# A change to a kernel

A Trainium2 kernel in raw Bass. Each change is traced through the code before it is run; then its result is given, and at the end why.

## The inputs

From the reference program:

~~~python
D_MODEL = 1024
BATCH = 1
SEQ = 128
DEPTH = 2
DEC_BATCH = 1
DEC_SEQ = 256
PAST_LEN = 128
GRID_W = 64
EPS = 1e-6
NEG_BIG = -1e30
ATTN_QBLK = 128
A_HEADS = 4
A_DIM = 32
ROPE_BASE = 10000.0
B_HEADS = 4
B_DK = 64
B_DV = 64
B_CHUNK = 32
C_HEADS = 4
C_DIM = 64
NA_WIN_H = 8
NA_WIN_W = 16
NA_QW = 16
NA_KW = NA_QW + NA_WIN_W
D_GROUPS = 4
D_GROUP_DIM = 64
A_W = A_HEADS * 2 * A_DIM
B_KW = B_HEADS * B_DK
B_VW = B_HEADS * B_DV
C_W = C_HEADS * C_DIM
D_W = D_GROUPS * D_GROUP_DIM
MIX_W = A_W + B_VW + C_W + D_W
PROJ_SPLITS = (A_W, A_W, A_W, B_KW, B_KW, B_KW, B_VW, B_VW, C_W, C_W, C_W, D_W)
PROJ_W = 3 * A_W + 3 * B_KW + 2 * B_VW + 3 * C_W + D_W
N_EXPERTS = 16
N_GROUPS = 4
TOP_K = 2
D_EXPERT = 512
kernel_name = "hybrid_dit_prefix_step"
_drawn_inputs = setup_inputs
def setup_inputs(seed: int = 0) -> dict:
    key = jax.random.key(seed)
    ks = jax.random.split(key, 26)
    f32 = jnp.float32
    nrm = lambda k, shape, s: jax.random.normal(k, shape, f32) * s
    return {
        "x_prompt": nrm(ks[0], (BATCH, SEQ, D_MODEL), 1.0),
        "x_sample": nrm(ks[1], (DEC_BATCH, DEC_SEQ, D_MODEL), 1.0),
        "cache_diff_k": nrm(ks[2], (DEC_BATCH, DEPTH, A_HEADS, PAST_LEN, 2 * A_DIM), 1.0),
        "cache_diff_v": nrm(ks[3], (DEC_BATCH, DEPTH, A_HEADS, PAST_LEN, 2 * A_DIM), 1.0),
        "cache_na_k": nrm(ks[4], (DEC_BATCH, DEPTH, C_HEADS, PAST_LEN, C_DIM), 1.0),
        "cache_na_v": nrm(ks[5], (DEC_BATCH, DEPTH, C_HEADS, PAST_LEN, C_DIM), 1.0),
        "state_hgrn": nrm(ks[6], (DEC_BATCH, DEPTH, 2, B_HEADS, B_DK, B_DV), 0.5),
        "c": nrm(ks[7], (DEC_BATCH, D_MODEL), 1.0),
        "c_ctx": nrm(ks[8], (D_MODEL,), 1.0),
        "norm1_g": 1.0 + nrm(ks[9], (DEPTH, D_MODEL), 0.05),
        "norm2_g": 1.0 + nrm(ks[10], (DEPTH, D_MODEL), 0.05),
        "ada_w": nrm(ks[11], (DEPTH, D_MODEL, 6 * D_MODEL), 0.5 * D_MODEL ** -0.5),
        "ada_b": nrm(ks[12], (DEPTH, 6 * D_MODEL), 0.02),
        "w_in": nrm(ks[13], (DEPTH, D_MODEL, PROJ_W), D_MODEL ** -0.5),
        "w_out": nrm(ks[14], (DEPTH, MIX_W, D_MODEL), MIX_W ** -0.5),
        "diff_lambda": nrm(ks[15], (DEPTH, 4, A_DIM), 0.1),
        "diff_subln_g": 1.0 + nrm(ks[16], (DEPTH, 2 * A_DIM), 0.05),
        "hgrn_lb_logits": nrm(ks[17], (DEPTH, 2, B_KW), 0.5),
        "hgrn_norm_g": 1.0 + nrm(ks[18], (DEPTH, B_DV), 0.05),
        "na_rpb": nrm(ks[19], (DEPTH, C_HEADS, 2 * NA_WIN_H - 1, 2 * NA_WIN_W - 1), 0.5),
        "router_w": nrm(ks[20], (D_MODEL, N_EXPERTS), D_MODEL ** -0.5),
        "router_b": nrm(ks[21], (N_EXPERTS,), 0.01),
        "moe_w_gate": nrm(ks[22], (DEPTH, N_EXPERTS, D_MODEL, D_EXPERT), D_MODEL ** -0.5),
        "moe_w_up": nrm(ks[23], (DEPTH, N_EXPERTS, D_MODEL, D_EXPERT), D_MODEL ** -0.5),
        "moe_w_down": nrm(ks[24], (DEPTH, N_EXPERTS, D_EXPERT, D_MODEL), D_EXPERT ** -0.5),
        "final_norm_g": 1.0 + nrm(ks[25], (D_MODEL,), 0.05),
    }
def setup_inputs(seed=0):
    import zlib
    import numpy as np
    out = dict(_drawn_inputs(seed))
    spreads = {}
    factors = {'state_hgrn': 8.0, 'hgrn_norm_g': 4.049}
    for name, (base, spread) in spreads.items():
        noise = np.random.default_rng([zlib.crc32(name.encode()), seed]).standard_normal(out[name].shape)
        drawn = base * np.exp(spread * noise) if base else spread * noise
        out[name] = __import__('jax').numpy.asarray(drawn.astype(out[name].dtype))
    for name, factor in factors.items():
        out[name] = (out[name] * factor).astype(out[name].dtype)
    return out
~~~

## The kernel

This version passes the check below. Parts that the changes do not touch are left out, as marked.

~~~python
import math
from contextlib import ExitStack
import numpy as np
import concourse.bass as bass
from concourse import mybir
F32 = mybir.dt.float32
U32 = mybir.dt.uint32
ALU = mybir.AluOpType
ACT = mybir.ActivationFunctionType
AX = mybir.AxisListType.X
P = 128
D = 1024
# ... lines 13 to 23 left out
BANKS = 8
SLOTS = 4
ESLOTS = 6
BLK = 4096
LEVELS = [64, 32, 16, 8, 4, 2, 1]
NLEV = len(LEVELS)
GRAM = NLEV + 1
DCOLS = 2 * NLEV * P + 4 * P + 2
TINY = 2.0 ** -60
RPB_H, RPB_W = 15, 31
RPER = 2 * GRID_W - 1
ADA_FIRST = [0, 1, 2, 3]
ADA_REST = list(range(4, 12))
WIN_ORDER = [2, 0, 1, 3, 4, 5]
EXP_PER_BODY = 4
CAP = 96
SMALL = 64
FIXED = 2
CAPS = [CAP, CAP, SMALL, CAP] + [SMALL, CAP, SMALL, CAP] * 2 + [SMALL] * 4
RANKS = NE - FIXED
NLARGE = CAPS[FIXED:].count(CAP)
RANK_OF = [CAPS[FIXED:at].count(CAPS[at]) + (0 if CAPS[at] == CAP else NLARGE) for at in range(FIXED, NE)]
MAXOV = 9
QT = 32
NOWHERE = 1 << 20
EMPTY = 1024
EJOBS = ["xt0", "xt1", "zt", "a", "dn0", "dn1", "u"]
NBODY = NE // EXP_PER_BODY
LATE = 2
PE_PICKS = [(2, 1)]
assert sorted(RANK_OF) == list(range(RANKS)) and RANK_OF[-LATE:] == list(range(RANKS - LATE, RANKS))
LARGE_ONLY = ("u", "dn1")
def uses_before(kind, e):
    if kind == "gate_rows":
        return sum(1 if c == CAP else 2 for c in CAPS[:e])
    if kind == "small":
        return sum(c == SMALL for c in CAPS[:e])
    return sum(c == CAP for c in CAPS[:e]) if kind in LARGE_ONLY else e
def use_of(kind, i, es):
    if isinstance(i, int):
        return uses_before(kind, i * EXP_PER_BODY + es)
    per_body = uses_before(kind, 2 * EXP_PER_BODY) - uses_before(kind, EXP_PER_BODY)
    return i * per_body + (uses_before(kind, EXP_PER_BODY + es) - per_body)
def cap_of(i, es):
    return CAPS[i * EXP_PER_BODY + es] if isinstance(i, int) else CAPS[EXP_PER_BODY + es]
HELD = [4, None]
BETWEEN = [[(l, j) for j in ADA_REST] for l in range(L)]
AHEAD = [[(l + 1, j) for j in ADA_FIRST if l + 1 < L] for l in range(L)]
PRE = [[("ada", 0, j) for j in ADA_FIRST if l == 0] + [("win", l, j) for j in WIN_ORDER] + [("ada", m, j) for m, j in BETWEEN[l]]
       + [("wout", l, j) for j in range(2)] + [("ada", m, j) for m, j in AHEAD[l]] for l in range(L)]
MIX_SLOTS = [[0, 1, 2, 3] + [0, 1, 2, 3, 0, 1] + [2, 0, 1, 2, 0, 1, 2, 0] + [1, 2] + [0, 1, 2, 0],
             [3, 1, 2, 0, 1, 2] + [0, 1, 2, 0, 1, 2, 0, 1] + [2, 0]]
EXPERT_SLOTS = [3, 0, 5, 1, 2, 4]
FIRST_PLACES = [5, 0, 2, 3, 4, 1, 5, 0]
def expert_slot(q):
    return EXPERT_SLOTS[FIRST_PLACES[q] if q < len(FIRST_PLACES) else q % ESLOTS]
assert all(len(a) == len(b) for a, b in zip(PRE, MIX_SLOTS))
SLOT_OF, NTH, BEFORE, LAST_IN = {}, {}, {}, {}
for l in range(L):
    for blk, slot in list(zip(PRE[l], MIX_SLOTS[l])) + [(("expert", l, q), expert_slot(q)) for q in range(3 * NE)]:
        BEFORE[blk] = LAST_IN.get(slot)
        SLOT_OF[blk], NTH[blk], LAST_IN[slot] = slot, NTH.get(LAST_IN.get(slot), 0) + 1, blk
MOD_ORDER = [(0, j) for j in ADA_FIRST] + [blk for l in range(L) for blk in BETWEEN[l] + AHEAD[l]]
MOD_BANK = 7
assert all(j % 4 == n % 4 for n, (_, j) in enumerate(MOD_ORDER))
assert 3 * NE % ESLOTS == 0 and 3 * EXP_PER_BODY % ESLOTS == 0
ISSUE = []
for l in range(L):
    early = [("expert", l, q) for q in range(2)]
    ahead = PRE[l][len(PRE[l]) - len(AHEAD[l]):]
    body = PRE[l][:len(PRE[l]) - len(ahead)] + ahead[0:1] + early + ahead[1:3]
    late_blocks = [2] + ahead[3:] + [3] if ahead else [3, 2]
    ISSUE.append(body + [("expert", l, q) if isinstance(q, int) else q for q in late_blocks] + [("expert", l, q) for q in range(4, 3 * NE)])
UNITS = [(t, hp) for t in range(NT) for hp in range(HP)]
ATT = [(m, t, h) for m in "AC" for t in range(NT) for h in range(H)]
NUNIT = len(UNITS)
FIRST_C = NT * H
PER_UNIT = 4
DENSE = {(0, 0): [("cq", 0)], (0, 2): [("cq", 1)], (1, 0): [("ck", 0)], (1, 2): [("ck", 1)], (2, 0): [("cvdu", 0)],
         (2, 2): [("cvdu", 1)], (3, 0): [("cvdu", 2)], (2, 1): [("cc",)], (3, 1): [("bo", 0)], (3, 2): [("du",)], (3, 3): [("dy",), ("nk",)],
# ... lines 104 to 109 stand in the diff
def group(l, j):
    return MOD_ORDER.index((l, j)) // 4
def dense_jobs(l, what):
    kind = what[0]
    if kind in ("cq", "ck", "cvdu"):
        return [(kind, l, what[1])]
    if kind == "bo":
        return [("bo", l, what[1])]
    if kind == "du":
        return [("du", l, c, w) for c in range(2) for w in range(2)]
    if kind == "dy":
        return [("dy", l, c) for c in range(2)]
    if kind == "mod":
        return [("mod", group(*BETWEEN[l][what[1] - 1]))]
    return [(kind, l)] if kind in ("cc", "nk") else []
def attend_jobs(l, i):
    jobs = [("sc", l, i, m) for m in range(2 if ATT[i][0] == "A" else 1)] if i < len(ATT) else []
    jobs += [("pT", l, i - 2)] if 0 <= i - 2 < len(ATT) else []
    return jobs + ([("ao", l, i - 3)] if i >= 3 else [])
def layer_jobs(l):
    jobs = [("mod", 0)] if l == 0 else []
    jobs += [("hT", 2 * l, k) for k in range(KC)]
    jobs += [("z", l, d, hp) for d in range(2) for hp in range(HP)] + [("aqk", l, t) for t in range(NT)]
    jobs += [("bq", l, 0), ("bq", l, 1)] + [("av", l, t) for t in range(NT)] + [("bvg", l, t) for t in range(NT)]
    jobs += [("aT", l, w, hp) for w in range(2) for hp in range(HP)]
    for u in range(NUNIT):
        jobs += [("kd", l, u)]
        for g in range(PER_UNIT):
            jobs += [("gram", l, u, h2, g // 2) for h2 in range(2)] if g in (0, 2) else []
            jobs += [("kv", l, u)] if g == 1 else []
            jobs += attend_jobs(l, PER_UNIT * u + g)
            for what in DENSE.get((u, g), []):
                jobs += dense_jobs(l, what)
    for i in range(PER_UNIT * NUNIT, len(ATT) + 3):
        jobs += attend_jobs(l, i)
    jobs += [("gbc", l, 0, s, b) for s in range(2) for b in range(2)] + [("mT", l, c) for c in (0, 1, 4, 5)]
    jobs += [("wo", l, 0, 0), ("wo", l, 1, 0)] + dense_jobs(l, ("mod", 8)) + [("mT", l, 2), ("mT", l, 3)]
    h2, hb = ([[(kind, l, t, b) for b in range(2)] for t in range(NT)] for kind in ("h2", "hb"))
    jobs += [("wo", l, 0, 1)] + h2[0] + [("wo", l, 1, 1)] + hb[0] + [("wo", l, 0, 2)] + h2[1] + [("wo", l, 1, 2)] + hb[1]
    jobs += [("rt", l, 0)] + h2[2] + [("lg", l), ("rt", l, 1)] + hb[2] + [("gbc", l, 1, s, b) for s in range(2) for b in range(2)]
    jobs += [("pos", l), ("cnt", l), ("lst", l)]
    return jobs
def place_jobs():
    place, n, uses = {}, 0, [0] * BANKS
    for l in range(L):
        for job in layer_jobs(l):
            b = n % MOD_BANK
            uses[b] += 1
            place[job] = (b, uses[b])
            n += 1
        if AHEAD[l]:
            b = EJOBS.index("u")
            uses[b] += 1
            place[("mod", group(*AHEAD[l][-1]))] = (b, uses[b])
        for b, kind in enumerate(EJOBS):
            place[(kind, l)] = (b, uses[b] + 1)
            uses[b] += uses_before(kind, NE) - (kind == "dn0")
        b = EJOBS.index("dn1")
        uses[b] += 1
        place[("dnz", l)] = (b, uses[b])
        for n_cm, kind in enumerate(("xt0", "xt1", "a", "u", "zt", "dn0")):
            b = EJOBS.index(kind)
            uses[b] += 1
            place[("cm", l, n_cm // 2, n_cm % 2)] = (b, uses[b])
    return place
def hybrid_step(nc, x_prompt, x_sample, cache_diff_k, cache_diff_v, cache_na_k, cache_na_v, state_hgrn, ada_w, ada_b,
                w_in, w_out, diff_lambda, diff_subln_g, hgrn_norm_g, router_w, router_b, moe_w_gate, moe_w_up,
                moe_w_down, final_norm_g, params, rpb_pad, consts, masks, slots0, outs):
    y_prompt, y_sample, new_diff_k, new_diff_v, new_na_k, new_na_v, new_state = outs
    place = place_jobs()
    with ExitStack() as ctx:
        def sb(name, shape, dt=F32):
            return ctx.enter_context(nc.sbuf_tensor(name, shape, dt))
        def sem(name):
            return ctx.enter_context(nc.semaphore(name))
        ring = sb("ring", [P, SLOTS, BLK])
        x = sb("x", [P, NT, D])
        extra = sb("extra", [P, ESLOTS - SLOTS, BLK])
        gate = sb("gate", [P, 2, D])
        big = sb("big", [P, 7168])
# ... lines 190 to 211 left out
        ps = ctx.enter_context(nc.psum_tensor("ps", [P, BANKS, 512], F32))
# ... lines 213 to 292 left out
        ident = cst(P)
        dftc = cst(2 * P)
        dftl = cst(2, 512)
# ... lines 296 to 319 left out
        ss, ms, rs, nt1 = (tmp(24) for _ in range(4))
# ... lines 321 to 343 left out
        eqv, oh1, oh2, rest, slotc = (rtr(NT * 4, 4) for _ in range(5))
        both, tmp3 = strided(oh1, 0, [NT * NE, 2], [NE, NT], [1, NE]), rtr(2, NT, NE)
# ... lines 346 to 349 left out
        cnt, novv, pin, pexc, ex2 = (rtr(NE) for _ in range(5))
# ... lines 351 to 357 left out
        m1, m2, gsc, gsel = (rtr(NT * 4) for _ in range(4))
# ... lines 359 to 362 left out
        full = [sem(f"bank{b}_filled") for b in range(BANKS)]
        free = [sem(f"bank{b}_read_out") for b in range(BANKS)]
# ... lines 365 to 371 left out
        d_yr = [[sem(f"expert_rows_landed{t}_{k}") for k in range(2)] for t in range(NT)]
# ... lines 373 to 379 left out
        ov = [{k: sem(f"ov{l}_{k}") for k in ("weights_landed", "tensor", "vector", "scalar", "list_landed", "gathered", "stored",
# ... lines 381 to 398 left out
        def bank(job, i=0):
            b, nth = place[job]
            return b, nth + i
        def begin(pe, job, i=0):
            b, nth = bank(job, i)
            if place[job][1] > 1:
                pe.wait_ge(free[b], nth - 1)
            return ps[:, b, :]
        def place_of(job):
            return ps[:, bank(job)[0], :]
        def ready(eng, job, i=0):
            b, nth = bank(job, i)
            eng.wait_ge(full[b], nth)
            return ps[:, b, :]
        def moved(eng, job, i=0):
            b, nth = bank(job, i)
            eng.wait_ge(free[b], nth)
        def release(eng, ins, job, i=0):
            b, nth = bank(job, i)
# ... lines 418 to 420 left out
        for l in range(L):
            for j, job in zip(WIN_ORDER, [("z", l, 1, 1), ("aqk", l, 2), ("av", l, 2), ("bvg", l, 2), ("ck", l, 1), ("cvdu", l, 2)]):
                last_job[("win", l, j)] = job
            for j in range(2):
                last_job[("wout", l, j)] = ("wo", l, j, NT - 1)
# ... lines 426 to 483 left out
        def _(sp):
# ... lines 485 to 516 left out
            for l in range(L):
                for i_n, blk in enumerate(ISSUE[l]):
# ... lines 519 to 527 left out
                    elif kind == "expert":
                        if j == HELD[l]:
                            sp.wait_ge(d_g[0], 16 * (NE // 2 * l + 1))
                        if j < ESLOTS and n >= SLOTS - 1:
                            if n == SLOTS + 1:
                                ready(sp, ("wo", l, 1, NT - 1))
                            else:
                                ready(sp, ("ao", l, len(ATT) - 1))
# ... lines 536 to 560 left out
        def _(pool):
# ... lines 562 to 577 left out
            for l in range(L):
                if l:
                    moved(pool, ("ao", l - 1, len(ATT) - 1))
# ... lines 581 to 646 left out
                for n, o_ in enumerate((oA, oB)):
                    if n == 0:
                        for i in range(FIRST_C - 2, FIRST_C):
                            moved(pool, ("ao", l, i))
# ... lines 651 to 718 left out
        def _(act):
# ... lines 720 to 789 left out
            for l in range(L):
# ... lines 791 to 843 left out
                def attend(i):
                    if i < len(ATT):
# ... lines 846 to 848 left out
                        if i >= 2:
                            ready(act, ("pT", l, i - 2))
# ... lines 851 to 860 left out
                    if 0 <= i - 2 < len(ATT):
                        nk = T if ATT[i - 2][1] else P
                        copy_out(wT[:, i % 2, 0:nk], ("pT", l, i - 2), nk)
                    if i >= 3:
                        m, t, h = ATT[i - 3]
                        p = ready(act, ("ao", l, i - 3))
# ... lines 867 to 870 left out
                        release(act, act.activation(dst, p[:, 0:64], ACT.Copy, scale=rsum[:, (i - 3) % 4, 0:1]), ("ao", l, i - 3))
# ... lines 872 to 973 left out
        def _(dve):
# ... lines 975 to 1018 left out
            def gate_diagonals(l, which):
                for n in range(4):
                    s, b = n // 2, n % 2
                    g = modv[:, l, (2 + 3 * which) * KC + 4 * b:(2 + 3 * which) * KC + 4 * b + 4, s:s + 1]
                    dve.tensor_tensor(diag[:, n, :, :], ident.unsqueeze(1).broadcast_to([P, 4, P]), g.broadcast_to([P, 4, P]),
# ... lines 1024 to 1054 left out
            def gated(l, b, t):
                job = ("wo", l, b, t)
# ... lines 1057 to 1129 left out
            for l in range(L):
# ... lines 1131 to 1492 left out
                for n, (t, k) in enumerate(PE_PICKS):
                    apart(dve.tensor_scalar(pick_diag[:, n, :], ident, kept[:, NT * k + t:NT * k + t + 1], None, ALU.mult))
# ... lines 1495 to 1552 left out
        def _(pe):
# ... lines 1554 to 1557 left out
            def fill(ins, job, i=0):
                ins.then_inc(full[bank(job, i)[0]], 1)
# ... lines 1560 to 1563 left out
            def keep_running(n, b=MOD_BANK):
                for _ in range(n):
                    pe.matmul(ps[:, b, :], ident, dftl[:, 0, :], start=True, stop=True)
# ... lines 1567 to 1576 left out
            def mod_turn(q, rows=rows):
                job = ("mod", q)
                p = begin(pe, job)
# ... lines 1580 to 1583 left out
            def gate_spread(l, which):
                for n in range(4):
                    job = ("gbc", l, which, n // 2, n % 2)
                    p = begin(pe, job)
                    pe.wait_ge(s_diag, 8 * l + 4 * which + n + 1)
                    fill(pe.matmul(p, ones, diag[:, n, :, :].rearrange("p a b -> p (a b)"), start=True, stop=True), job)
            def transposes(job, srcs):
                p = begin(pe, job)
                for n, s in enumerate(srcs):
                    ins = pe.transpose(p[:, n * P:(n + 1) * P], s, ident)
# ... lines 1594 to 1599 left out
            def hidden_by_tile(n):
                def turned(p, k, t):
                    return pe.transpose(p[:, t * P:(t + 1) * P], xn[:, t, k * P:(k + 1) * P], ident)
                pe.wait_ge(s_xn[0], n + 1)
                early = []
                for k in range(MOD_BANK):
                    early.append(begin(pe, ("hT", n, k)))
                    turned(early[k], k, 0)
                pe.wait_ge(s_xn[1], n + 1)
                for k in range(MOD_BANK):
                    turned(early[k], k, 1)
                pe.wait_ge(s_xn[2], n + 1)
                for k in range(MOD_BANK):
                    fill(turned(early[k], k, 2), ("hT", n, k))
                transposes(("hT", n, KC - 1), [xn[:, t, (KC - 1) * P:KC * P] for t in range(NT)])
            def by_token(l, w, job, t, c0, c1):
                p = begin(pe, job)
                fill(matmuls(p[:, 0:c1 - c0], [(hT[:, k, t * P:(t + 1) * P], w[:, k, c0:c1]) for k in range(KC)]), job)
            def by_feature(l, w, job, c):
                p = begin(pe, job)
                for k in range(KC):
                    if job[0] == "z":
                        moved(pe, ("hT", 2 * l, k))
                    ins = pe.matmul(p[:, 0:T], w[:, k, c * P:(c + 1) * P], hT[:, k, :], start=(k == 0), stop=(k == KC - 1))
                fill(ins, job)
            pe.wait_ge(s_sc, 1)
            for l in range(L):
                if l == 0:
                    for j, n in zip(ADA_FIRST, (3, 1, 2, 0)):
                        mod_rows(0, j)
                        if j == 0:
                            pe.wait_ge(d_const, 16)
                        keep_running(n, MOD_BANK - 1)
                    mod_turn(0)
                    hidden(0)
                else:
                    hidden_by_tile(2 * l)
                def dense(what):
                    kind = what[0]
                    if kind in ("cq", "ck"):
                        by_feature(l, slot(l, "win", 4), (kind, l, what[1]), what[1] + (2 if kind == "ck" else 0))
                    if kind == "cvdu":
                        by_token(l, slot(l, "win", 5), ("cvdu", l, what[1]), what[1], 0, 512)
                    if kind == "cc":
                        pe.wait_ge(d_cache, 64 * (l + 1))
                        transposes(("cc", l), [cachek[:, 2, 2 * hp:2 * hp + 2, :].rearrange("p a b -> p (a b)") for hp in range(HP)])
                    if kind == "bo":
                        t = what[1]
                        for hp in range(HP):
                            for h2 in range(2):
                                moved(pe, ("gram", l, t * HP + hp, h2, 1))
                        for u in range(HP, NUNIT if t else HP):
                            moved(pe, ("kv", l, u))
                        job = ("bo", l, t)
                        p = begin(pe, job)
                        for hp in range(HP):
                            if t:
                                for d in range(2):
                                    pe.matmul(p[:, hp * P:(hp + 1) * P], qdec[:, t - 1, hp, d, :],
                                              (S0 if (t == 1) == (d == 0) else S1)[:, hp, d, :], start=(d == 0), stop=False)
                            for h2 in range(2):
                                h = 2 * hp + h2
                                ins = pe.matmul(p[:, 64 * h:64 * h + 64], attT[:, 2 * (t * HP + hp) + h2, :],
                                                tok[:, t, BV + 64 * h:BV + 64 * h + 64], start=(t == 0), stop=(t == 0 or h2 == 1))
                        fill(ins, job)
                    if kind == "du":
                        for t in range(NT):
                            moved(pe, ("cvdu", l, t))
                        for c in range(2):
                            ch = slice(DU + c * P, DU + (c + 1) * P)
                            p = begin(pe, ("du", l, c, 0))
                            fill(pe.matmul(p[:, 0:256], tok[:, 0, ch], dftc, start=True, stop=True), ("du", l, c, 0))
                            p = begin(pe, ("du", l, c, 1))
                            fill(matmuls(p, [(tok[:, 1 + t, ch], dftl[:, t, :]) for t in range(2)]), ("du", l, c, 1))
                    if kind == "dy":
                        for c in range(2):
                            job = ("dy", l, c)
                            p = begin(pe, job)
                            moved(pe, ("du", l, c, 0))
                            moved(pe, ("du", l, c, 1))
                            matmuls(p[:, 0:P], [(chc, Ud[:, c, 0:P]), (chs, Ud[:, c, P:2 * P])])
                            fill(matmuls(p[:, P:T], [(chc, Ud[:, c, 256:512]), (chs, Ud[:, c, 512:768])]), job)
                    if kind == "nk":
                        for hp in range(HP):
                            moved(pe, ("ck", l, hp))
                        transposes(("nk", l), [ckT[:, hp, 0:P] for hp in range(HP)])
                    if kind == "ada":
                        mod_rows(*BETWEEN[l][what[1]])
                    if kind == "mod":
                        mod_turn(group(*BETWEEN[l][what[1] - 1]))
                def attend(i):
                    if i == 0:
                        for w in range(2):
                            for hp in range(HP):
                                moved(pe, ("aT", l, w, hp))
                    if i == FIRST_C:
                        moved(pe, ("cc", l))
                        for hp in range(HP):
                            moved(pe, ("cq", l, hp))
                            moved(pe, ("ck", l, hp))
                    if i < len(ATT):
                        m, t, h = ATT[i]
                        hp, h2 = h // 2, h % 2
                        keys = slice(P, 4 * P) if t else slice(0, P)
                        nk = T if t else P
                        for mp in range(2 if m == "A" else 1):
                            job = ("sc", l, i, mp)
                            p = begin(pe, job)
                            if m == "A":
                                r = slice(64 * h2 + 32 * mp, 64 * h2 + 32 * mp + 32)
                                q, k = aqT, akT
                            else:
                                r = slice(64 * h2, 64 * h2 + 64)
                                q, k = cqT, ckT
                            kw = {"tile_position": (r.start, 0)} if m == "A" else {}
# ... lines 1715 to 1720 stand in the diff
                        m, t, h = ATT[i - 3]
                        c0 = AV if m == "A" else CV
                        job = ("ao", l, i - 3)
                        p = begin(pe, job)
                        moved(pe, ("pT", l, i - 3))
                        w_ = wT[:, (i - 3) % 2, :]
                        vt = [tok[:, tt, c0 + 64 * h:c0 + 64 * h + 64] for tt in range(NT)]
                        v = [cachek[:, 1 if m == "A" else 3, h, :], vt[1], vt[2]] if t else [vt[0]]
                        fill(matmuls(p[:, 0:64], [(w_[:, n * P:(n + 1) * P], v[n]) for n in range(len(v))]), job)
                def grams(u, g):
                    t, hp = UNITS[u]
                    d_, at = dec[u % 2], NLEV * 2 * P
                    halves = [(("gram", l, u, h2, g), slice(64 * h2, 64 * h2 + 64)) for h2 in range(2)]
                    banks = [begin(pe, job) for job, _ in halves]
                    for k in range(4 * g, min(4 * g + 4, GRAM)):
                        last = []
                        for p, (_, r) in zip(banks, halves):
                            if k < NLEV:
                                a, b = (d_[r, (2 * k + side) * P:(2 * k + side + 1) * P] for side in range(2))
                            else:
                                a, b = d_[r, at:at + P], qT[r, hp, t * P:(t + 1) * P]
                            last.append(pe.matmul(p[:, (k % 4) * P:(k % 4 + 1) * P], a, b, start=True, stop=True))
                    for ins, (job, _) in zip(last, halves):
                        fill(ins, job)
                def decayed_keys(u):
                    dirs = (0, 1) if UNITS[u][0] == 0 else (UNITS[u][0] - 1,)
                    if u == 1:
                        begin(pe, ("kd", l, u))
                        keep_running(2, bank(("kd", l, u))[0])
                    pe.wait_ge(s_X, l * NUNIT + u + 1)
                    at = NLEV * 2 * P
                    transposes(("kd", l, u), [dec[u % 2][:, at + (2 + d) * P:at + (3 + d) * P] for d in dirs])
                def key_values(u):
                    t, hp = UNITS[u]
                    job = ("kv", l, u)
                    p = begin(pe, job)
                    moved(pe, ("kd", l, u))
                    for k in range(2 if t == 0 else 1):
                        ins = pe.matmul(p[:, k * P:(k + 1) * P], kdT[:, u % 2, k, :], tok[:, t, BV + hp * P:BV + (hp + 1) * P],
                                        start=True, stop=True)
                    fill(ins, job)
                w = slot(l, "win", 2)
                for d in range(2):
                    for hp in range(HP):
                        by_feature(l, w, ("z", l, d, hp), 2 * d + hp)
                w = slot(l, "win", 0)
                for t in range(NT):
                    by_token(l, w, ("aqk", l, t), t, 0, 512)
                w = slot(l, "win", 1)
                for hp in range(HP):
                    by_feature(l, w, ("bq", l, hp), 2 + hp)
                for t in range(NT):
                    by_token(l, w, ("av", l, t), t, 0, 256)
                w = slot(l, "win", 3)
                for t in range(NT):
                    by_token(l, w, ("bvg", l, t), t, 0, 512)
                pe.wait_ge(s_rope, l + 1)
                if l == 0:
                    pe.wait_ge(d_cache, 64)
                else:
                    pe.wait_ge(d_cache, 64 * (l + 1))
                for hp in range(HP):
                    transposes(("aT", l, 0, hp), [tok[:, t, AQ + hp * P:AQ + (hp + 1) * P] for t in range(NT)])
                for hp in range(HP):
                    kc = cachek[:, 0, 2 * hp:2 * hp + 2, :].rearrange("p a b -> p (a b)")
                    kt = [tok[:, t, AK + hp * P:AK + (hp + 1) * P] for t in range(NT)]
                    transposes(("aT", l, 1, hp), [kt[0], kc, kt[1], kt[2]])
                for t in range(NT):
                    moved(pe, ("av", l, t))
                    moved(pe, ("bvg", l, t))
                for u in range(NUNIT):
                    decayed_keys(u)
                    for g in range(PER_UNIT):
                        if g in (0, 2):
                            grams(u, g // 2)
                        if g == 1:
                            key_values(u)
                        attend(PER_UNIT * u + g)
                        for what in DENSE.get((u, g), []):
                            dense(what)
                for i in range(PER_UNIT * NUNIT, len(ATT) + 3):
                    attend(i)
                gate_spread(l, 0)
                dense(("ada", 7))
                def mixed_turned(c):
                    src = (oA, oB, oC)[c // 2]
                    transposes(("mT", l, c), [src[:, t, (c % 2) * P:(c % 2 + 1) * P] for t in range(NT)])
                def projected(b, t, p, ks):
                    w = slot(l, "wout", b)
                    for k in ks:
                        ins = pe.matmul(p, hT[:, k, t * P:(t + 1) * P], w[:, k, :], start=(k == WO_ORDER[0]), stop=(k == WO_ORDER[-1]))
                    return ins
                pe.wait_ge(s_post, 2 * l + 1)
                for i in range(len(ATT) - BANKS, len(ATT)):
# ... lines 1815 to 1827 stand in the diff
                for c in (2, 3):
                    mixed_turned(c)
                for c in (2, 3):
                    moved(pe, ("mT", l, c))
                for b in range(2):
                    fill(projected(b, 0, early[b], WO_ORDER[6:8]), ("wo", l, b, 0))
                def wout(b, t):
                    fill(projected(b, t, begin(pe, ("wo", l, b, t)), WO_ORDER), ("wo", l, b, t))
                def hidden_tile(t):
                    pe.wait_ge(s_xn[t], 2 * l + 2)
                    for b in range(2):
                        transposes(("h2", l, t, b), [xn[:, t, k * P:(k + 1) * P] for k in range(4 * b, 4 * b + 4)])
                def hidden_back(t):
                    for b in range(2):
                        moved(pe, ("h2", l, t, b))
                    for b in range(2):
                        transposes(("hb", l, t, b), [h2T[:, k, t * P:(t + 1) * P] for k in range(4 * b, 4 * b + 4)])
                def route(n, a, b):
                    job = ("rt", l, n)
                    p = begin(pe, job)
                    for k in range(0, KC, 4):
                        for g in range(4):
                            ins = pe.matmul(p[32 * g:32 * g + 32, 0:b - a], wrt[:, k + g, :], h2T[:, k + g, a:b], start=(k == 0),
                                            stop=(k == KC - 4), tile_position=(0, 32 * g))
                    fill(ins, job)
                pe.wait_ge(d_row, 16 * 5)
                wout(0, 1)
                hidden_tile(0)
                wout(1, 1)
                hidden_back(0)
                wout(0, 2)
                hidden_tile(1)
                wout(1, 2)
                hidden_back(1)
                route(0, 0, 2 * P)
                for blk in AHEAD[l][0:1]:
                    mod_rows(*blk)
                if not AHEAD[l]:
                    keep_running(2)
                hidden_tile(2)
                lg = begin(pe, ("lg", l))
                moved(pe, ("rt", l, 0))
                for t in range(2):
                    pe.matmul(lg[:, t * NE:(t + 1) * NE], logT[:, t * P:(t + 1) * P], fold16, start=True, stop=True)
                for b in range(2):
                    moved(pe, ("h2", l, 2, b))
                route(1, 2 * P, T)
                moved(pe, ("rt", l, 1))
                fill(pe.matmul(lg[:, 2 * NE:3 * NE], logT[:, 2 * P:T], fold16, start=True, stop=True), ("lg", l))
                hidden_back(2)
                for blk in AHEAD[l][1:2]:
                    mod_rows(*blk)
                gate_spread(l, 1)
                job = ("pos", l)
                p = begin(pe, job)
                pe.wait_ge(s_sel, l + 1)
                sel = selm.rearrange("p t e -> p (t e)")
                pe.matmul(p[:, 0:NT * NE], tri, sel, start=True, stop=False)
                pe.matmul(p[:, NE:NT * NE], ones, sel[:, 0:2 * NE], start=False, stop=False)
                fill(pe.matmul(p[:, 2 * NE:NT * NE], ones, sel[:, 0:NE], start=False, stop=True), job)
                job = ("cnt", l)
                p = begin(pe, job)
                fill(matmuls(p[:, 0:NE], [(ones, selm[:, b, :]) for b in range(NT)]), job)
                job = ("lst", l)
                p = begin(pe, job)
                pe.wait_ge(s_inpl, l + 1)
                fill(matmuls(p[0:CAP, 0:3 * NE], [(inplace[:, n, :], record[:, n, :, :].rearrange("p v e -> p (v e)"))
                                                  for n in range(2 * NT)]), job)
                for blk in AHEAD[l][2:]:
                    mod_rows(*blk)
                def turn(kind, e, srcs):
                    p = begin(pe, (kind, l), e)
                    for n, s in enumerate(srcs):
                        ins = pe.transpose(p[:, n * CAP:(n + 1) * CAP], s, ident[0:CAP, 0:CAP])
                    fill(ins, (kind, l), e)
                def turn_rows(i, es):
                    pe.wait_ge(d_g[es % 2], i * (16 * EXP_PER_BODY // 2) + 16 * (NE // 2 * l + es // 2 + 1))
                    for b in range(2):
                        turn(f"xt{b}", i * EXP_PER_BODY + es, [xg[0:CAP, es % 2, k * P:(k + 1) * P] for k in range(4 * b, 4 * b + 4)])
                def quarter(p, g, a, w, start, stop):
                    return pe.matmul(p[QT * g:QT * (g + 1), :], a, w, start=start, stop=stop, tile_position=(0, QT * g))
                def expert(i, es, first=False, last=False, next_=True):
# ... lines 1910 to 1919 left out
                    if not last:
# ... lines 1921 to 1926 left out
                        p = begin(pe, ("a", l), e)
# ... lines 1928 to 1940 left out
                    if not last and large:
                        n_u = use_of("u", i, es)
                        p = begin(pe, ("u", l), n_u)
# ... lines 1944 to 1948 left out
                    if not first:
# ... lines 1950 to 1954 left out
                        p = begin(pe, *job)
# ... lines 1956 to 1962 left out
                    if not first and before_large:
                        n_dn = use_of("dn1", i, es - 1)
                        p = begin(pe, ("dn1", l), n_dn)
# ... lines 1966 to 1973 left out
                with pe.If(n_ov > 0):
# ... lines 1975 to 1978 left out
                    with pe.Fori(0, n_ov) as r:
                        pe.wait_ge(o_["gathered"], 16 * r + 16)
                        for k in range(KC):
                            ins = pe.transpose(ps[:, k // 4, (k % 4) * CAP:(k % 4 + 1) * CAP], xov[0:CAP, k * P:(k + 1) * P], ident[0:CAP, 0:CAP])
# ... lines 1983 to 1990 left out
                        for f in range(FC):
                            ins = pe.transpose(ps[:, 4, f * CAP:(f + 1) * CAP], zb[0:CAP, f * P:(f + 1) * P], ident[0:CAP, 0:CAP])
# ... lines 1993 to 1999 left out
                if not AHEAD[l]:
                    keep_running(4)
# ... lines 2002 to 2012 left out
                keep_running(2)
                pe.wait_ge(s_fold, l + 1)
                for t in range(NT):
                    on_pe = [(n, k) for n, (tt, k) in enumerate(PE_PICKS) if tt == t]
                    for b in range(2):
                        job = ("cm", l, t, b)
                        p = begin(pe, job)
# ... lines 2020 to 2024 left out
                    for n, k in on_pe:
                        pe.wait_ge(d_yr[t][k], 16 * (l + 1))
                        for b in range(2):
                            job = ("cm", l, t, b)
                            fill(pe.matmul(place_of(job), pick_diag[:, n, :], yr[k][:, t, b * 512:(b + 1) * 512], start=False, stop=True), job)
                if l < L - 1:
                    keep_running(4)
def constants():
# ... lines 2033 to 2037 left out
    parts.append(np.concatenate([c, s], 1) / math.sqrt(P))
    c, s = dft(2 * P)
    parts.append((np.concatenate([c, s], 1) / math.sqrt(2 * P)).reshape(2, P, 512).transpose(1, 0, 2))
# ... lines 2041 to 2046 left out
    parts.append(np.repeat(cos, 2, -1).reshape(2, P, 32).transpose(1, 0, 2))
    parts.append(sin.reshape(2, P, 16).transpose(1, 0, 2))
# ... lines 2049 to 2051 left out
    parts.append(np.where((kc[None] >= start[:, None]) & (kc[None] < start[:, None] + 16), 0.0, -1e30))
    parts.append(np.ones((P, P)))
    parts.append((np.arange(P)[:, None] == (32 * (np.arange(8) // 2) + np.arange(8) % 2)[None]).astype(np.float64))
    parts.append(np.tile(np.array([4.0, 3.0, 2.0, 1.0]), (P, 1)))
    parts.append(np.triu(np.ones((P, P)), 1))
    parts += [np.tile(v.astype(np.float64), (P, 1)) for v in (np.arange(NE), np.arange(NE) * T, np.arange(MAXOV))]
    parts.append((np.arange(P)[:, None] % 32 == np.arange(NE)[None]).astype(np.float64))
    parts.append(np.full((P, 1), EPS))
    parts.append(np.tile(np.arange(P, dtype=np.float64), (P, 1)))
    token = np.arange(T).reshape(NT, P)
    parts.append(np.stack([np.stack([token - EMPTY, 2 * token + k - EMPTY], -1) for k in range(2)]).transpose(2, 0, 1, 3))
    parts.append(np.tile(np.array(RANK_OF, np.float64), (P, 1)))
# ... lines 2064 to 2070 left out
def level_masks():
    s, t = np.arange(P)[:, None], np.arange(P)[None]
    out = []
    for m in LEVELS:
        same = s // (2 * m) == t // (2 * m)
        out.append(same & (s // m % 2 != t // m % 2))
    out.append(s == t)
# ... lines 2078 to 2108 left out
~~~

## The check

Each version is built for the chip and then run in the instruction-level simulator with its race detector on. The run must end, and the outputs must be finite and agree with the reference within bounds. A version can fail by a data race, a semaphore race, a deadlock, NaN or inf, wrong values, a read of memory that it has not written, or a refusal by the build. The simulator fills memory that was never written with NaN and refuses most reads of bytes that still belong to an earlier tile. The race detector takes semaphore waits and drains, with what follows from them, as order. Queue order serves between TensorE's matmuls and transposes, except in the row-tile case below; on another engine it does not order a compute instruction's write after an earlier compute instruction's read, whatever the distance. It also counts as data races, when nothing orders them, two engines on one PSUM bank and 32-partition quadrant, reads included; two matmuls from different row tiles of one tiling mode into one bank and quadrant; and two Pool instructions in which different Q7 cores both read or both write the same 16 partitions, the cores being counted from each operand's start partition. A wait on an engine's compute instruction covers its earlier compute instructions. Most reads of SBUF or PSUM bytes last written under another tensor's name are refused, padding included.

## Change 1, to the kernel above

~~~diff
--- before.py
+++ after.py
@@ -104,6 +104,7 @@
          (1, 3): [("ada", 0)], (4, 0): [("ada", 1)], (4, 1): [("ada", 2)], (4, 3): [("ada", 3)], (5, 1): [("ada", 4)],
          (5, 2): [("mod", 4), ("ada", 5)], (5, 3): [("ada", 6), ("bo", 1), ("bo", 2)]}
 NORM_A = FIRST_C + 4
+BUSY_BEFORE_TURNS = {19: 2, 21: 1}
 WO_ORDER = [0, 1, 4, 5, 6, 7, 2, 3]
 AQ, AK, AV, BV, BG, CV, DU = 0, 256, 512, 768, 1024, 1280, 1536
 PTOK = 1792
@@ -1715,6 +1716,9 @@
                             fill(pe.matmul(p[:, 0:nk], q[r, hp, t * P:(t + 1) * P], k[r, hp, keys], start=True, stop=True, **kw), job)
                     if 0 <= i - 2 < len(ATT):
                         m, t, h = ATT[i - 2]
+                        if i in BUSY_BEFORE_TURNS:
+                            begin(pe, ("pT", l, i - 2))
+                            keep_running(BUSY_BEFORE_TURNS[i], bank(("pT", l, i - 2))[0])
                         pe.wait_ge(s_w, l * len(ATT) + i - 1)
                         transposes(("pT", l, i - 2), [prob[:, i % 2, 0, n * P:(n + 1) * P] for n in range(3 if t else 1)])
                     if i >= 3:
@@ -1815,13 +1819,13 @@
                     moved(pe, ("ao", l, i))
                 for c in (0, 1, 4, 5):
                     mixed_turned(c)
+                early = [begin(pe, ("wo", l, b, 0)) for b in range(2)]
+                keep_running(1, bank(("wo", l, 0, 0))[0])
                 for c in (0, 1, 4, 5):
                     moved(pe, ("mT", l, c))
                 for c in range(2):
                     moved(pe, ("dy", l, c))
-                early = []
                 for b in range(2):
-                    early.append(begin(pe, ("wo", l, b, 0)))
                     projected(b, 0, early[b], WO_ORDER[0:6])
                 dense(("mod", 8))
                 pe.wait_ge(s_post, 2 * l + 2)
~~~

### Trace

1. The diff in order.
 - Hunk 1 adds the dictionary `BUSY_BEFORE_TURNS = {19: 2, 21: 1}`.
 - Hunk 2, in PE `attend(i)`, adds at i = 19 and 21 a `begin` on `("pT", l, i - 2)` and two or one filler matmuls into that job's bank, ahead of the `s_w` wait.
 - Hunk 3 moves `begin` for `("wo", l, 0, 0)` and `("wo", l, 1, 0)` above the `moved` waits on `mT` and `dy`, and adds one filler into the bank of `("wo", l, 0, 0)`.

2. Indices. `ATT` has 2·3·4 = 24 entries and `FIRST_C` = 12. For i = 19 the turn is job 17, entry ("C", 1, 1); for i = 21 it is job 19, ("C", 1, 3). Both are below 24, so `place` holds them in both layers. `bank(job)` returns (b, nth), and `[0]` gives an integer bank from 0 to 6.

3. Who had the pT bank before? `place_jobs` numbers jobs modulo 7. Going back from ("pT", l, 17) at u = 4, g = 3: sc19, ao15, pT16, sc18, gram 1, gram 0, ao14. (4,1) holds only `("ada", 2)`, which yields no job. The seventh back is ao14. ACT reads it in one activation, and `release` is attached to that instruction. The filler comes after `pe.wait_ge(free[b], nth - 1)`, so the read is finished.

4. For i = 21 at u = 5, g = 1: sc21, kv, ao17, pT18, sc20, gram 1, gram 0. The predecessor is ("gram", l, 5, 0, 0), written from row tile 0 of 64 rows. Could the full-array filler collide with that row tile? It waits for the gram's release, which needs the gram's fill, so the matmuls have completed. The reader of the gram is in left-out lines; its single count on `free[b]` is the same one the transposes' own `begin` waits for. Does the later `s_w` wait supply something that count lacked? Nothing printed shows a reader outside the release protocol.

5. Values in the pT bank. `keep_running` writes all 512 columns with `start=True, stop=True`, then `transposes` writes 3·128 = 384 columns, since t = 1. ACT copies nk = T = 384 after `ready`. The filler has no `then_inc`, so `full[b]` does not rise early. The Trainium skill's PSUM page states that TensorE matmuls start and complete in program order and PSUM writes land in issue order. The transposes therefore land on top. Each is a write over its own 128 columns, and the same filler-then-transposes sequence stands in `decayed_keys` at u = 1, in a bank whose data is then used. Columns 384 to 511 are not read.

6. Could the earlier `begin` deadlock? Old order: free wait after `s_w`. New order: free wait, fillers, `s_w`, and the repeated free wait. No PE fill lies between the old and new position, so the set of waits before the transposes is unchanged. The second `begin` asks the same value and closes at once.

7. Predecessors in hunk 3. Jobs before ("wo", l, 0, 0): mT5, mT4, mT1, mT0, gbc(1,1), gbc(1,0), gbc(0,1). So its bank last held gbc(0,1); ("wo", l, 1, 0) follows gbc(1,0). The mT banks are the four between, all distinct from these, so ACT or DVE copying an mT job does not meet the filler in its bank. ("dy", l, c) is much older than seven jobs.

8. Deadlock in hunk 3: all gbc and the four mT fills are issued already. The shifted range contains no fill, and the order of its waits does not matter, because `mod 8`, `mT` 2 and 3 come later in both versions.

9. Does the filler spoil the projection? `projected` starts with k = `WO_ORDER[0]` = 0 and `start=True`. Per the skill's PSUM page that clears the has_written bits of the bank and overwrites the output. All 512 columns are covered, b = 1 lies in another bank, and the second part `WO_ORDER[6:8]` continues the same group. The mod turn uses bank 7, and `mT` 2 and 3 take the two following banks of the rotation after the two wo banks.

10. Operands of the filler: `ident` and `dftl[:, 0, :]` are constants waited for by `d_const` in layer 0 ahead of these sites; dftl is read again by `du` in every layer, so it stays finite. The output is 512 fp32, one bank.

11. Weighing. The riskiest new access is the filler into the wo00 bank, earlier than before against the reader of gbc(0,1), whose lines are left out; `begin`'s `pe.wait_ge(free[b], nth - 1)` orders it. No count changes, and every filler value in a column that is read is overwritten before `full` rises. A pass is forecast.

Verdict before the run: it passes the check (chance of passing: 95 in 100).

### Result

The version passed the check.

## Why change 1 passed

A near version failed with a data race:

~~~text
PsumBankConflict: PSUM bank conflict (core 0): Activation READ(ps) and the earlier PE WRITE(ps) both use PSUM bank 6, partitions 0-31, and nothing orders them: the earlier instruction is PE instruction #362 and engine Activation is only synchronized with PE instructions through #349.
Prior Instruction I-7254 :  PE Matmult out=[dt.float32@ps_set+3200:[[4096, 128], [1, 384]]] in=[dt.float32@const_set+512:[[2304, 128], [1, 384]], dt.float32@const_set:[[2304, 128], [1, 128]]] start_tensor_calc=True stop_tensor_calc=True tile_size=(128, 128) tile_position=(0, 0) 
[cut]
~~~

From that version to this one:

~~~diff
--- before.py
+++ after.py
@@ -105,5 +105,5 @@
          (5, 2): [("mod", 4), ("ada", 5)], (5, 3): [("ada", 6), ("bo", 1), ("bo", 2)]}
 NORM_A = FIRST_C + 4
-BUSY_BEFORE_SCORES, BUSY_BEFORE_TURNS = {10: 3}, {19: 3, 21: 2}
+BUSY_BEFORE_TURNS = {19: 2, 21: 1}
 WO_ORDER = [0, 1, 4, 5, 6, 7, 2, 3]
 AQ, AK, AV, BV, BG, CV, DU = 0, 256, 512, 768, 1024, 1280, 1536
@@ -1689,8 +1689,4 @@
                     if kind == "mod":
                         mod_turn(group(*BETWEEN[l][what[1] - 1]))
-                def beside_output(i, n):
-                    p = place_of(("ao", l, i - 4))
-                    for _ in range(n):
-                        pe.matmul(p[:, P:512], ident, dftl[:, 0, P:512], start=True, stop=True)
                 def attend(i):
                     if i == 0:
@@ -1703,6 +1699,4 @@
                             moved(pe, ("cq", l, hp))
                             moved(pe, ("ck", l, hp))
-                    if i in BUSY_BEFORE_SCORES:
-                        beside_output(i, BUSY_BEFORE_SCORES[i])
                     if i < len(ATT):
                         m, t, h = ATT[i]
@@ -1724,5 +1718,6 @@
                         m, t, h = ATT[i - 2]
                         if i in BUSY_BEFORE_TURNS:
-                            beside_output(i, BUSY_BEFORE_TURNS[i])
+                            begin(pe, ("pT", l, i - 2))
+                            keep_running(BUSY_BEFORE_TURNS[i], bank(("pT", l, i - 2))[0])
                         pe.wait_ge(s_w, l * len(ATT) + i - 1)
                         transposes(("pT", l, i - 2), [prob[:, i % 2, 0, n * P:(n + 1) * P] for n in range(3 if t else 1)])
~~~

It could most easily break where a filler enters a PSUM bank that another engine may still be reading. In `attend`, `begin(pe, ("pT", l, i - 2))` stands before `keep_running`, so `pe.wait_ge(free[b], nth - 1)` waits for the previous user's release. For i = 19 that user is ao14, released by ACT's own activation. For i = 21 it is gram (u = 5, h2 = 0, half 0). Its release lines are not printed. The moved `begin` calls for `("wo", l, b, 0)` give the same wait. The first real matmul or the three transposes then overwrite the filler in the columns that are read before `full` rises.

The near version's `beside_output` took `place_of(("ao", l, i - 4))`, which has no wait, and wrote `p[:, P:512]` while ACT could be reading columns 0:64 of that bank. The message fits: offset 3200 = 6·512 + 128, with 384 columns. At i = 10 the job is ao6, number 83 of layer 0, and 83 mod 7 = 6. The bank alone does not decide it: at i = 21 the job is ao17, number 146, also in bank 6. The instruction numbers do point to i = 10. After ao6's fill come two transposes of `cc`, eight gram matmuls and three fillers, 13 in all, which is the distance from #349 to #362. At i = 21 only four PE instructions follow ao17's fill up to the last filler. The score call is therefore the site that fits, though the message names neither job. Disjoint columns do not help. The deciding rule, in the message and on the Trainium skill's PSUM page, is that two engines may not be in one bank and quadrant unordered, reads included.

On a chip. No chip run of this version is shown, and a pass in the simulator leaves that open.

The trace in hindsight. The forecast was right. Steps 3 and 4 decided it, with step 7 for the projection: seven jobs back give ao14, gram 0 and gbc(0,1), and the recounts agree.

Step 9 is false in "The mod turn uses bank 7": `layer_jobs` includes the `("mod", 8)` job and `place_jobs` gives it `n % MOD_BANK`, the bank right after ("wo", l, 1, 0). It is false too that mT 2 and 3 "take the two following banks": they take the second and third after that wo bank. They still miss both wo banks, so the conclusion stands.

Steps 4 and 11 rested on left-out readers of the gram and gbc banks. The pass settles those doubts for the checker.

To carry over. When filler matmuls are added to keep TensorE busy, check that the target bank's previous reader has been waited for, even if the columns are disjoint, and that the next real write starts afresh before the fill is signalled.
